# A change to a kernel

A Trainium2 kernel in raw Bass. Each change is traced through the code before it is run; then its result is given, and at the end why.

## The inputs

From the reference program:

~~~python
D_MODEL = 1024
BATCH = 1
SEQ = 256
DEPTH = 2
D_MIX = D_MODEL
D_FF = 2816
NSA_HEADS = 8
NSA_KV_GROUPS = 2
NSA_HEAD_DIM = 64
NSA_GROUP_SIZE = NSA_HEADS // NSA_KV_GROUPS
NSA_OUT = NSA_HEADS * NSA_HEAD_DIM
NSA_KV_DIM = NSA_KV_GROUPS * NSA_HEAD_DIM
CMP_BLOCK = 32
CMP_STRIDE = 16
SLC_BLOCK = 64
SLC_TOPK = 8
WINDOW = 512
Q_BLOCK = 128
POOL_WINDOWS = (2, 4, 8, 16)
POOL_GROUPS = 4
POOL_GROUP_DIM = 64
POOL_DIM = POOL_GROUPS * POOL_GROUP_DIM
GLA_HEADS = 4
GLA_KEY_DIM = 32
GLA_VAL_DIM = 64
GLA_GATE_RANK = 16
GLA_TAU = 16.0
GLA_CHUNK = 64
GLA_QK = GLA_HEADS * GLA_KEY_DIM
GLA_OUT = GLA_HEADS * GLA_VAL_DIM
IN_SPLITS = (NSA_OUT, NSA_KV_DIM, NSA_KV_DIM, NSA_KV_DIM, NSA_KV_DIM, NSA_KV_DIM, NSA_KV_DIM,
             3 * NSA_HEADS, POOL_DIM, GLA_QK, GLA_QK, GLA_OUT, GLA_GATE_RANK, GLA_OUT)
D_IN = NSA_OUT + 6 * NSA_KV_DIM + 3 * NSA_HEADS + POOL_DIM + 2 * GLA_QK + 2 * GLA_OUT + GLA_GATE_RANK
ALPHA = (2.0 * DEPTH) ** 0.25
LN_EPS = 1e-5
def setup_inputs(seed=0):
    out = dict(first_inputs(seed))
    for name, value in second_inputs(seed + 1).items():
        if name != "x":
            out[name + "_2"] = value
    return out
def setup_inputs(seed=0):
    import zlib
    import numpy as np
    out = dict(_drawn_inputs(seed))
    spreads = {}
    factors = {'cmp_pe': 3.684,
     'gla_ba': 3.363,
     'gla_norm_g': 3.501,
     'ada_b_2': 2.834,
     'ln_mix_b_2': 3.331,
     'ln_ffn_g_2': 8.388,
     'ln_ffn_b_2': 9.415,
     'mlstm_conv_b_2': 4.379,
     'mlstm_norm_w_2': 35.122,
     'mlstm_skip_2': 42.294,
     's5_lambda_re_2': 64.0,
     's5_lambda_im_2': 54.36,
     's5_b_re_2': 47.824,
     's5_b_im_2': 63.448,
     's5_c_re_2': 63.232,
     's5_c_im_2': 49.792,
     's5_log_dt_2': 40.752,
     's5_b_glu_2': 23.86,
     'ln_mix_g_2': 3.007}
    for name, (base, spread) in spreads.items():
        noise = np.random.default_rng([zlib.crc32(name.encode()), seed]).standard_normal(out[name].shape)
        drawn = base * np.exp(spread * noise) if base else spread * noise
        out[name] = __import__('jax').numpy.asarray(drawn.astype(out[name].dtype))
    for name, factor in factors.items():
        out[name] = (out[name] * factor).astype(out[name].dtype)
    return out
~~~

## The kernel

This version passes the check below. Parts that the changes do not touch are left out, as marked.

~~~python
from contextlib import ExitStack
import numpy as np
import concourse.bass as bass
from concourse import mybir
F32 = mybir.dt.float32
F32R = mybir.dt.float32r
U32 = mybir.dt.uint32
ALU = mybir.AluOpType
ACT = mybir.ActivationFunctionType
AX_X = mybir.AxisListType.X
P = 128
SEQ = 256
NT = SEQ // P
D = 1024
KD = D // P
DEPTH = 2
D_FF = 2816
CHUNK = 512
# ... lines 19 to 26 left out
HEADS, HD, GROUPS = 8, 64, 2
# ... lines 28 to 31 left out
GLA_H, GLA_K, GLA_V, GLA_CHUNK, GLA_TAU = 4, 32, 64, 64, 16.0
# ... lines 33 to 39 left out
ML_INNER, ML_HEADS, ML_CONV, QKV_BLOCK = 2 * D, 4, 4, 4
# ... lines 41 to 44 left out
EXPERTS = 8
# ... lines 46 to 48 left out
def shape_constants():
# ... lines 50 to 79 left out
    parts["experts"] = np.tile(np.arange(EXPERTS)[None, :], (P, 1))
    at, cols, start = {}, [], 0
    for name, a in parts.items():
        a = np.asarray(a, np.float32)
        at[name] = (start, a.shape[1])
        cols.append(a)
        start += a.shape[1]
    return at, np.ascontiguousarray(np.concatenate(cols, 1))
class Count:
    def __init__(self, sem):
        self.sem, self.value = sem, 0
# ... lines 91 to 97 left out
        self.sem, self.names = sem, list(names)
        self.at = {n: i + 1 for i, n in enumerate(self.names)}
# ... lines 100 to 105 left out
    def after(self, name, rep=0):
# ... lines 107 to 109 left out
        self.slot, self.landed, self.over, self.before = slot, landed, over, before
class Ring:
# ... lines 112 to 114 left out
    def take(self, slot=None, dmas=1, over=None):
        if slot is None:
            slot = self.next
            self.next = (slot + 1) % SLOTS
        self.landed[slot][0] += 16 * dmas
        if over is None:
            self.uses[slot] += 1
            over = self.freed[slot], self.uses[slot]
        before, self.over[slot] = self.over[slot], [over, over]
        return Panel(slot, self.landed[slot][0], over, [b for i, b in enumerate(before) if b is not None and b not in before[:i]])
    def take_place(self, place, over):
        slot, at = divmod(place, 2)
        self.landed[slot][at] += 16
        before, self.over[slot][at] = self.over[slot][at], over
# ... lines 129 to 131 left out
        self.place, self.landed, self.before = place, landed, before
# ... lines 133 to 145 left out
def build_program(nc, A, out, const_at, upto=None):
    stages = STAGES if upto is None else STAGES[:STAGES.index(upto) + 1]
    with ExitStack() as ctx:
        program(nc, A, out, const_at, stages, ctx)
def program(nc, A, out, const_at, stages, ctx):
    def sb(name, shape, dt=F32):
        return ctx.enter_context(nc.sbuf_tensor(name, shape, dt))
    def sem(name):
        return ctx.enter_context(nc.semaphore(name))
# ... lines 155 to 161 left out
    x = sb("x", [P, NT, D])
    lnp = sb("lnp", [P, 3, D])
# ... lines 164 to 182 left out
    router = sb("router", [P, KD, EXPERTS])
    mod_col = sb("mod_col", [P, DEPTH, 6, KD])
    gate_dram = nc.dram_tensor("gate_rows", [4, D], F32, kind="Internal").ap()
    ARENA = 18480
    places = (("ring", [P, SLOTS, SLOT]), ("tail", [P, HALF]), ("xT", [P, KD, SEQ]), ("z", [P, NT, D]), ("arena", [P, ARENA]))
    with ExitStack() as named:
        ring, tail, xT, z, arena = (named.enter_context(nc.sbuf_tensor(n, shape, F32)) for n, shape in places)
    ring_r, tail_r, xT_r, z_r, arena_r = (sb(n + "_r", shape, F32R) for n, shape in places)
    class Carve:
        def __init__(self, start=0, end=ARENA, of=None):
            self.at, self.end, self.of = start, end, arena if of is None else of
        def take(self, *dims, parts=P):
            n = int(np.prod(dims))
            v = self.of[0:parts, self.at:self.at + n]
            self.at += n
            assert self.at <= self.end, (self.at, self.end)
            if len(dims) == 1:
                return v
            names = "abcd"[:len(dims)]
            return v.rearrange(f"p ({' '.join(names)}) -> p {' '.join(names)}", **dict(zip(names[1:], dims[1:])))
    cv = Carve()
    cols_a_nat = cv.take(P)
    cols_b_nat = cv.take(P)
    lam_nat = cv.take(P, parts=96)
    dt_nat = cv.take(2, parts=96)
    pe_nat = cv.take(DEPTH * 2, 2, HD, parts=CMP_BLOCK)
    ring_landed = [sem(f"ring_landed{i}") for i in range(SLOTS + 1)]
    half_landed = [sem(f"half_landed{i}") for i in range(SLOTS - 1)]
    ring_freed = [sem(f"ring_freed{i}") for i in range(SLOTS + 1)]
    x_landed, consts_landed, params_landed = sem("x_landed"), sem("consts_landed"), sem("params_landed")
    params_clear = sem("params_clear")
    mix_params_landed, second_params_landed = sem("mix_params_landed"), sem("second_params_landed")
    param_rows = sem("param_rows")
    param_cols = sem("param_cols")
    param_ready = sem("param_ready")
    dve_step, act_step, pool_step = sem("dve_step"), sem("act_step"), sem("pool_step")
    lnp_landed = sem("lnp_landed")
    first_tile_done = sem("first_tile_done")
    acc_done = sem("acc_done")
    var_ready, std_ready = sem("var_ready"), sem("std_ready")
    x_ready = sem("x_ready")
    x_turned, xT_ready = sem("x_turned"), sem("xT_ready")
    upper_ready, lower_ready, halves_used = sem("upper_ready"), sem("lower_ready"), sem("halves_used")
    xh_ready, xl_ready = sem("xh_ready"), sem("xl_ready")
    act_ready, h_ready = sem("act_ready"), sem("h_ready")
    h_turned, hT_ready, hL_ready = sem("h_turned"), sem("hT_ready"), sem("hL_ready")
    ada_landed = [sem(f"ada_landed{j}") for j in range(2)]
    ada_ready, mod_done, mod_ready, gate_row_ready, gate_stored = (
        sem("ada_ready"), sem("mod_done"), sem("mod_ready"), sem("gate_row_ready"), sem("gate_stored"))
    b_landed, c_landed, bias_landed = sem("b_landed"), sem("c_landed"), sem("bias_landed")
    route_done, routed, route_exp = sem("route_done"), sem("routed"), sem("route_exp")
    chosen, ranked, over_ready = sem("chosen"), sem("ranked"), sem("over_ready")
    pick_ready, gathered, xg_ready = sem("pick_ready"), sem("gathered"), sem("xg_ready")
# ... lines 236 to 241 stand in the diff
    six = range(6)
    mixP = Events(sem("mix_pe"), ["ga", "gqk", "pre", "gv", "gr", "q0", "q1", "kdT", "at", "kskw", "dS", "vs", "vwgl", "kcvc",
                                  "gla0", "gla1", "s0", "s1", "cmp1", "t0", "t1", "v0", "s2", "v1", "s3", "cmp2", "sc",
                                  "t2", "u", "s4", "v2", "pool1", "t3", "pool2", "v3", "s5", "pcT", "oC", "t4", "oc0",
                                  "v4", "t5", "oc1", "wo0"])
    mixA = Events(sem("mix_act"), ["ga", "abs", "ex", "ln1", "eb", "enb", "ekd", "sr", "q0", "q1", "kdT", "kskw", "vs", "vw",
                                   "gates", "sq0", "sq1", "ss_std", "e0", "e1", "pT0", "pT1", "g1", "e2", "e3", "pT2",
                                   "pc_exp", "u", "pool1", "pT3", "e4", "pool2", "pcT", "oC", "oT0", "pT4", "e5", "pT5",
                                   "oT1"])
    mixV = Events(sem("mix_dve"), ["gqk", "gl_v", "gl_b", "gl_dd", "gv", "gl_kd", "at", "s_blk", "zc", "ss", "m0", "m1", "oC0",
                                   "oC1", "p0", "p1", "pT0", "pT1", "m2", "g1rep", "m3", "kcT", "vblk", "p2", "pc_bias",
                                   "pc_sub", "pT2", "p3", "pc", "m4", "pT3", "p4", "m5", "pT4", "p5", "pT5"])
    mixG = Events(sem("mix_pool"), ["zeros", "sr"])
    eight = range(8)
    turned = [f"{t}{i}" for t in range(NT) for i in range(4)]
    mlP = Events(sem("ml_pe"), [f"in{j}" for j in range(9)] + ["reps"] + [f"in{j}" for j in range(9, 16)] +
                 ["gates", "v0", "v1", "gsel"] + [f"v{j}" for j in range(2, 8)] + ["F"] + [f"q{j}" for j in six] +
                 ["abc", "q6", "q7", "S0", "S1", "T0", "T1"] + [f"n{j}" for j in eight] + [f"h{i}" for i in turned] +
                 ["wo0", "wo1", "wo2"])
    mlA = Events(sem("ml_act"), ["up0", "up1", "xh0", "xh1"] + [n for j in eight for n in (f"up{j + 2}", f"in{j}")] +
                 [n for j in range(8, 16) for n in (f"up{j + 2}", f"in{j}", f"xc{j - 8}") if n not in ("up16", "up17")] +
                 ["parts", "abs", "ex", "ln1"] + [f"q{j}" for j in eight] +
                 ["E0", "E1", "em", "T0", "T1", "skip0", "hstd0", "skip1", "skip2", "skip3", "hstd1"])
    mlV = Events(sem("ml_dve"), ["lo0", "xl0", "xl1", "lo1", "bd_v", "spread"] +
                 [n for j in eight for n in (f"lo{j + 2}", f"conv{j}")] +
                 ["lo10", "gate_fold", "lo11", "qk_fold"] + [f"lo{j}" for j in range(12, 16)] + ["bd_q", "v0", "v1", "v2", "gts"] +
                 [f"v{j}" for j in range(3, 8)] +
                 ["logf", "diag", "am0", "am1", "m0", "m1", "sd0", "sd1", "mv0", "hn0", "hs00", "hs01", "hs02", "hs03",
                  "mv1", "hn1", "hs10", "hs11", "hs12", "hs13"])
    mlG = Events(sem("ml_pool"), ["zeros"] + [f"y{i}" for i in turned])
    S5_UNITS = 2 * KD
    def s5_pe_order():
        names = []
        for n in range(S5_UNITS + 4):
            if n < S5_UNITS:
# ... lines 277 to 347 left out
    def landed_half(pn, e=None):
        slot, at = divmod(pn.place, 2)
        n = pn.landed if e is None else e * STRIDE["landed"][slot][at] + pn.landed
        return (ring_landed, half_landed)[at][slot], n
    def place(pn, of=None):
        slot, at = divmod(pn.place, 2)
        return (ring if of is None else of)[:, slot, at * HALF:(at + 1) * HALF]
# ... lines 355 to 361 left out
    def load_half(sp, pn, src, e=None):
        if pn.before is not None:
            freed, n = pn.before
            sp.wait_ge(freed, n if e is None else e * FFN_HALVES + n)
# ... lines 366 to 396 left out
    def mix_params_sp(sp):
# ... lines 398 to 405 left out
        for i in range(2):
            half = slice(i * HD, (i + 1) * HD)
# ... lines 408 to 471 left out
    def modulate(eng, q, i):
# ... lines 473 to 475 left out
        for k in range(4):
            dst, src = xT[:, 4 * b + k, t * P:(t + 1) * P], psum[:, i, k * P:(k + 1) * P]
            scale, shift = (mod_col[:, l, 3 * w + v, 4 * b + k:4 * b + k + 1] for v in (1, 0))
            if eng is nc.scalar:
# ... lines 480 to 489 left out
    def split_xT_dve(dve, q, t):
        for b in range(2):
            i = 2 * t + b
            part = slice(4 * b, 4 * b + 4), slice(t * P, (t + 1) * P)
            dve.wait_ge(xT_ready, 4 * q + i + 1)
            dve.tensor_tensor(xT_r[:, part[0], part[1]], psum[:, i, :].rearrange("p (k n) -> p k n", k=4),
                              xh[:, t, part[0], :], ALU.subtract).then_inc(xl_ready, 1)
# ... lines 497 to 499 left out
    def split_u_dve(dve, n, t):
        part = slice(t * P, (t + 1) * P)
        dve.wait_ge(xh_ready, NT * n + t + 1)
        dve.tensor_tensor(xT_r[:, :, part], xT[:, :, part], xh[:, t, :, :], ALU.subtract).then_inc(xl_ready, 2)
# ... lines 504 to 522 left out
    def ln_dve(dve, step, m, source, ready, between=None, measured=None, own=None):
        half = m in (0, 2, 3, 5)
# ... lines 525 to 527 left out
        def residual(t):
            if own is not None:
# ... lines 530 to 539 left out
        def statistics(t):
            if own is None:
# ... lines 542 to 545 left out
        def center(t):
            dve.scalar_tensor_tensor(z[:, t, :], z[:, t, :], mv[:, t, 0:1], lnp[:, 0, :], ALU.subtract,
# ... lines 548 to 556 left out
        statistics(0)
        dve.wait_ge(lnp_landed, lnp_count(m))
        dve.wait_ge(var_ready, NT * m + 1)
        center(0)
        scale(0)
        if between is not None:
            between()
        dve.wait_ge(*ready[1])
        residual(1)
        statistics(1)
        if measured is not None:
            measured()
        dve.wait_ge(var_ready, NT * m + 2)
        center(1)
        scale(1)
    def ln_act(act, m, t):
        half = m in (0, 2, 3, 5)
        if m == 0 and t == 0:
            act.wait_ge(param_rows, 1)
        act.wait_ge(var_ready, NT * m + t + 1)
        act.activation(std[:, t:t + 1], mv[:, t, 1:2], ACT.Sqrt,
                       bias=eps[:, 0:1] if half else eps[:, 1:2]).then_inc(std_ready, 1)
    def acc(t, half=None):
        if half is None:
            return psum[:, 4 + 2 * t:6 + 2 * t, :].rearrange("p b n -> p (b n)")
        return psum[:, 4 + 2 * t + half, :]
    FFN_OF = {0: 0, 2: 1, 3: 2, 5: 3, 7: 4}
    cv = Carve(of=arena_r)
    hT = cv.take(FT, SEQ)
    hTl = cv.take(FT, SEQ)
    cv = Carve(cv.at)
    act_g = cv.take(2, CHUNK)
    h = cv.take(2, CHUNK)
    ada_acc = cv.take(CHUNK)
    ada_w = cv.take(2, KD, CHUNK // 2)
    ada_w_end = cv.at
# ... lines 593 to 600 stand in the diff
    cv = Carve(of=arena_r)
    hT_slots, hTl_slots = cv.take(FT, P), cv.take(FT, P)
    xg = cv.take(KD, P)
# ... lines 604 to 613 stand in the diff
            self.n = key if isinstance(key, int) else None
            runs = key if e is None else e + 5
            self.halves = runs * FFN_HALVES
            self.first = key * NG if e is None else e * (NC * tiles) + 5 * NG
            self.hT, self.hTl = (hT, hTl) if tiles == NT else (hT_slots, hTl_slots)
        def next(self):
            return Pass(self.key, self.tiles, self.e + 1)
        def x_parts(self, k, t):
            if self.tiles == 1:
                return xg[:, k, :], xgl[:, k, :]
            return xh[:, t, k, :], xT_r[:, k, t * P:(t + 1) * P]
        def h_parts(self, f, t):
            return self.hT[:, f, t * P:(t + 1) * P], self.hTl[:, f, t * P:(t + 1) * P]
        def banks(self, c, t):
            b = 2 * self.tiles * ((c + 1) % 2) + 2 * t
            return psum[:, b, :], psum[:, b + 1, :]
        def groups(self, c):
            return self.first + self.tiles * (c + 1)
        def before(self, g, lag=2):
            v = self.first + (g - lag + 1)
            return v if not isinstance(v, int) or v > 0 else None
    def half_of(i):
        if i < UP_HALVES:
            c, j = divmod(i, 4)
            return ("g", c, j) if j < (2 if c < NC - 1 else 1) else ("u", c, j - (2 if c < NC - 1 else 1))
        return "d", 2 * (i - UP_HALVES), 0
    def ffn_sp(sp, key, wg, wu, wd, e=None):
        for i in range(FFN_HALVES):
            kind, c, j = half_of(i)
            if kind == "d":
                src = rows(wd)[:, c:c + 2, :]
            else:
                c0, w = CHUNKS[c]
                k = slice(j * KD // 2, (j + 1) * KD // 2) if c < NC - 1 else slice(0, KD)
                src = rows(wg if kind == "g" else wu)[:, k, c0:c0 + w]
            load_half(sp, PN[key, i], src, e)
# ... lines 650 to 655 left out
    def ffn_pe(pe, r):
# ... lines 657 to 726 left out
        def last_halves():
            q = [q for q in FFN_OF if FFN_OF[q] == r.n][0]
            last = range(FFN_HALVES - UPPERS, FFN_HALVES)
            for t in range(tiles):
                for i in last:
# ... lines 732 to 734 left out
                    up_ = upper[i % UPPERS].rearrange("p (f n) -> p f n", n=D)
                    low = place(PN[key, i], ring_r).rearrange("p (f n) -> p f n", n=D)
                    for f in range(2):
                        if t == 1 and (i, f) == (FFN_HALVES - 1, 1):
                            turn_x(pe, q + 1, 0)
                        for half in range(2):
                            cols = slice(half * CHUNK, (half + 1) * CHUNK)
                            mm = three(acc(t, half), r.h_parts(f0 + f, t), up_[:, f, cols], low[:, f, cols],
# ... lines 743 to 747 left out
        def half_down(i):
# ... lines 749 to 751 left out
            up_ = upper[i % UPPERS].rearrange("p (f n) -> p f n", n=D)
            low = low.rearrange("p (f n) -> p f n", n=D)
# ... lines 754 to 758 left out
            for f, t, half in products:
                cols = slice(half * CHUNK, (half + 1) * CHUNK)
                mm = three(acc(t, half), r.h_parts(f, t), up_[:, f - f0, cols],
                           low[:, f - f0, cols], f == 0, f == FT - 1)
# ... lines 763 to 786 left out
        has_mod = r.n is not None and r.n < 4
        for i in range(FFN_HALVES):
            if i < UP_HALVES and i % 4 == 0:
                c = i // 4
                if tiles == NT and e is not None and c == 0:
# ... lines 792 to 801 left out
            if r.n is not None and i < 3:
                if i == 0:
                    opening()
            elif r.n is not None and i >= FFN_HALVES - UPPERS:
# ... lines 806 to 827 left out
    def upper_act(act, r, i):
        act.wait_ge(*landed_half(PN[r.key, i], r.e))
        before = PN[r.key, "upper"][i // 2].before if r.e is None and i < UPPERS else []
        if before and before[0][0] is not halves_used:
            for b in before:
                act.wait_ge(*b)
        elif r.e is not None or r.key * FFN_HALVES + i >= UPPERS:
            act.wait_ge(halves_used, r.halves + (i - UPPERS + 1))
        act.copy(upper[i % UPPERS], place(PN[r.key, i])).then_inc(upper_ready, 1)
    def lower_dve(dve, r, i):
        raw, low = place(PN[r.key, i]), place(PN[r.key, i], ring_r)
        dve.wait_ge(upper_ready, r.halves + (i + 1))
        dve.tensor_tensor(low, raw, upper[i % UPPERS], ALU.subtract).then_inc(lower_ready, 1)
# ... lines 841 to 846 left out
    def ffn_act(act, r):
        tiles = r.tiles
        def silu(c):
            w = CHUNKS[c][1]
            for t in range(tiles):
                g = tiles * c + t
                v = r.before(g)
                if v is not None:
# ... lines 855 to 864 left out
        for i in range(FFN_HALVES):
            if i + 2 < FFN_HALVES:
                if i > 0 or r.n is None:
                    upper_act(act, r, i + 2)
            elif r.e is not None:
                with act.If(r.e < EXPERTS - 1):
# ... lines 871 to 883 left out
    def ffn_dve(dve, step, r):
        tiles = r.tiles
        def hidden(c):
# ... lines 887 to 889 left out
            for t in range(tiles):
                g = tiles * c + t
                v = r.before(g)
                if v is not None:
# ... lines 894 to 897 left out
        def lower_h(c):
            nf = CHUNKS[c][1] // P
            for t in range(tiles):
                part = slice(4 * c, 4 * c + nf), slice(t * P, (t + 1) * P)
                dve.wait_ge(hT_ready, r.first + (tiles * c + t + 1))
                dve.tensor_tensor(r.hTl[:, part[0], part[1]],
                                  r.banks(c, t)[0][:, 0:nf * P].rearrange("p (f n) -> p f n", f=nf),
                                  r.hT[:, part[0], part[1]], ALU.subtract).then_inc(hL_ready, 1)
        has_mod = r.n is not None and r.n < 4
        for i in range(FFN_HALVES):
            if i == UP_HALVES - 1 and r.e is None:
                lower_h(NC - 2)
            if i + 2 < FFN_HALVES:
                if i > 0 or r.n is None:
                    lower_dve(dve, r, i + 2)
            elif r.e is not None:
                with dve.If(r.e < EXPERTS - 1):
                    lower_dve(dve, r.next(), i + 2 - FFN_HALVES)
            if i - 1 in GATE_END and GATE_END[i - 1] > 0 or i == UP_HALVES + 1:
                c = GATE_END[i - 1] - 1 if i - 1 in GATE_END else NC - 1
                if i != UP_HALVES - 1 or r.e is not None:
# ... lines 919 to 959 left out
        v, part = divmod(a, 2)
# ... lines 961 to 992 left out
    cv = Carve()
# ... lines 994 to 1026 left out
    cv = Carve(cv.at, of=arena_r)
# ... lines 1028 to 1031 left out
    def bank(i):
        return psum[:, i, :]
    def mix_sp(sp, l):
# ... lines 1035 to 1048 left out
        for i in range(2):
            pn = PN["mix", l, "out", i]
            cols = slice(i * CHUNK, (i + 1) * CHUNK)
            attended = A["w_out"][l][0:NSA, cols].rearrange("(g r d) n -> g d r n", g=GROUPS, r=REP)
            dst = panel(pn, KD, CHUNK)
            load_panel(sp, pn, [(dst[g * HD:(g + 1) * HD, 0:REP, :], attended[g]) for g in range(GROUPS)] +
                       [(dst[:, REP:KD, :], rows(A["w_out"][l])[:, REP:KD, cols])])
# ... lines 1056 to 1058 left out
    def group_rows(g):
        return slice(g * HD, (g + 1) * HD)
# ... lines 1061 to 1063 left out
    def mix_pe(pe, l, q):
# ... lines 1065 to 1102 left out
        def values(i):
# ... lines 1104 to 1106 left out
            cols = slice(r0 * P, (r0 + nr) * P)
            for kt in range(t + 1):
                for g in range(GROUPS):
                    from_ = g * CHUNK + kt * nr * P
                    mm = pe.matmul(bank(1 + 2 * t)[group_rows(g), cols], vv[:, b, kt, g * HD:(g + 1) * HD],
# ... lines 1112 to 1149 left out
        for t in range(NT):
            for hh in range(GLA_H):
                part = slice(hh * GLA_K, (hh + 1) * GLA_K)
# ... lines 1153 to 1160 left out
        for n, dst in enumerate((half(5, 1), half(4, 0), half(5, 0))):
            part = slice((n % 2) * GLA_CHUNK, (n % 2 + 1) * GLA_CHUNK)
# ... lines 1163 to 1175 left out
        for t in range(NT):
            dst = half(1 + 2 * t, 0)
            for n in (2 * t, 2 * t + 1):
                part = slice((n % 2) * GLA_CHUNK, (n % 2 + 1) * GLA_CHUNK)
# ... lines 1180 to 1360 left out
    def mix_dve(dve, step, l):
        def link(ins):
            ins.then_inc(*step.one())
            dve.wait_ge(*step.now())
# ... lines 1365 to 1372 left out
        link(dve.scalar_tensor_tensor(gl_min, gl_min, 0.0, gl_abs, ALU.min, ALU.subtract))
# ... lines 1374 to 1376 left out
        dve.tensor_tensor(gl_ekd.rearrange("p (n c) -> p n c", c=GLA_CHUNK),
                          b4[:, :, GLA_CHUNK - 1:GLA_CHUNK].to_broadcast([P, 4, GLA_CHUNK]), b4, ALU.subtract)\
# ... lines 1379 to 1394 left out
        for n, (of, first) in enumerate(((5, SEQ), (4, 0), (5, 0))):
            for hh in range(GLA_H):
                part, cols = slice(hh * GLA_K, (hh + 1) * GLA_K), slice(hh * GLA_V, (hh + 1) * GLA_V)
                dS = bank(of)[part, first:first + SEQ][:, cols]
                if n == 0:
                    ins = dve.tensor_copy(s_blk[part, 1, cols], dS)
                else:
                    ins = dve.scalar_tensor_tensor(s_blk[part, n + 1, cols], s_blk[part, n, cols],
# ... lines 1403 to 1421 left out
        gate = gates[:, :, :].rearrange("p t (g r b) -> p t b g r", b=3, g=GROUPS)
# ... lines 1423 to 1427 left out
        def probs(i):
# ... lines 1429 to 1433 left out
            link(dve.tensor_tensor(w, w, gate[:, t, 1 + b, :, r0:r0 + nr], ALU.mult))
# ... lines 1435 to 1481 left out
        dve.tensor_tensor(pcf, pcf, pc_max.unsqueeze(2).to_broadcast([P, NT * HEADS, CMP_STRIDE]), ALU.subtract)\
# ... lines 1483 to 1493 left out
        link(dve.tensor_tensor(each, each, gate[:, :, 0, :, :], ALU.mult))
# ... lines 1495 to 1513 left out
    cv = Carve()
# ... lines 1515 to 1552 left out
    def mlstm_sp(sp):
# ... lines 1554 to 1557 left out
        for i in range(4):
            pn = PN["ml", "out", i]
            load_panel(sp, pn, [(panel(pn, 4, D), rows(A["mlstm_w_out_2"][0])[:, 4 * i:4 * i + 4, :])])
    ml_upper = [ring_r[:, 3, c0:c0 + HALF].rearrange("p (k n) -> p k n", k=KD) for c0 in (0, HALF)]
    ml_xh = tail_r[:, :].rearrange("p (k n) -> p k n", k=KD)
    def ml_half(j, of=None):
        w = (ring if of is None else of)[:, PN["ml", "in", j // 2].slot, :].rearrange("p (k n) -> p k n", k=KD)
# ... lines 1565 to 1574 left out
    def ml_lower_dve(dve, j):
        dve.wait_ge(*mlA.after(f"up{j}"))
        dve.tensor_tensor(ml_half(j, ring_r), ml_half(j), ml_upper[j % 2], ALU.subtract).then_inc(*mlV.inc(f"lo{j}"))
    def ml_split_act(act):
# ... lines 1579 to 1581 left out
        for b in range(2):
            part = slice(4 * b, 4 * b + 4)
            act.copy(ml_xh[:, part, :], xT[:, part, :]).then_inc(*mlA.inc(f"xh{b}"))
    def ml_split_dve(dve):
        for b in range(2):
            part = slice(4 * b, 4 * b + 4)
            dve.wait_ge(*mlA.after(f"xh{b}"))
            dve.tensor_tensor(xT_r[:, part, :], xT[:, part, :], ml_xh[:, part, :], ALU.subtract)\
               .then_inc(*mlV.inc(f"xl{b}"))
    def mlstm_pe(pe):
# ... lines 1592 to 1598 left out
        def repeat_rows():
            pe.wait_ge(second_params_landed, NSECOND[0])
            pe.wait_ge(*mlV.after("spread"))
# ... lines 1602 to 1607 left out
        for j in range(2 * NP2):
# ... lines 1609 to 1611 left out
            for i in range(2):
                cols, dst_i = slice(i * P, (i + 1) * P), dst[:, i * SEQ:(i + 1) * SEQ]
                for k in range(KD):
                    if j == 0 and i == 0 and k % 4 == 0:
                        pe.wait_ge(*mlA.after(f"xh{k // 4}"))
                    pe.matmul(dst_i, low[:, k, cols], ml_xh[:, k, :], start=k == 0, stop=False)
                    pe.matmul(dst_i, ml_upper[j % 2][:, k, cols], ml_xh[:, k, :], start=False, stop=False)
                for k in range(KD):
                    if j == 0 and i == 0 and k % 4 == 0:
                        pe.wait_ge(*mlV.after(f"xl{k // 4}"))
                    mm = pe.matmul(dst_i, ml_upper[j % 2][:, k, cols], xT_r[:, k, :], start=False, stop=k == KD - 1)
# ... lines 1623 to 1626 left out
        for which, src in enumerate((xc, xm)[::-1]):
            for ct in range(ML_T):
# ... lines 1629 to 1632 left out
                rows_ = slice(32 * (ct % 4), 32 * (ct % 4 + 1))
# ... lines 1634 to 1706 left out
        def mixed_out(t, i):
# ... lines 1708 to 1710 left out
            for k in range(4):
                for half in range(2):
                    mm = pe.matmul(ml_acc(t)[:, half * CHUNK:(half + 1) * CHUNK], xc[:, 4 * i + k, t * P:(t + 1) * P],
                                   panel(pn, 4, D)[:, k, half * CHUNK:(half + 1) * CHUNK],
# ... lines 1715 to 1780 left out
    def mlstm_dve(dve, step):
        bd_q, diag, sd, sdT = ml_scratch()
        def link(ins):
            ins.then_inc(*step.one())
            dve.wait_ge(*step.now())
# ... lines 1786 to 1797 left out
        ins.then_inc(*mlV.inc("spread"))
# ... lines 1799 to 1850 left out
        dve.scalar_tensor_tensor(logf[:, :, :], gts[:, :, ML_HEADS:], 0.0, logf[:, :, :], ALU.min, ALU.subtract)\
# ... lines 1852 to 1855 left out
        link(dve.tensor_tensor(ml_a[:, :, :], gts[:, :, 0:ML_HEADS], f_ps, ALU.subtract))
# ... lines 1857 to 1891 left out
        def normalized(t, ins):
# ... lines 1893 to 1898 left out
            for hh in range(ML_HEADS):
                ins = dve.tensor_scalar(hn[:, t, hh * ML_HD:(hh + 1) * ML_HD], bank(VALUE_BANKS[t * ML_HEADS + hh]),
                                        ml_mv[:, t, hh, 0:1], ml_rs[:, t, hh:hh + 1], ALU.subtract, ALU.mult)
# ... lines 1902 to 1921 left out
    def mlstm_pool(pool, step):
        pool.memset(gate_fold[:, :, :, :], 0.0).then_inc(*mlG.inc("zeros"))
        for t in range(NT):
            for i in range(4):
                pool.wait_ge(*mlV.after(f"hs{t}{i}"))
                own = slice(4 * i, 4 * i + 4), slice(t * P, (t + 1) * P)
# ... lines 1928 to 1931 left out
    cv = Carve()
# ... lines 1933 to 1937 left out
    phase = Carve(y_end).take(QUAD, SEQ)
    sig = arena[:, 2048:4096].rearrange("p (i n) -> p i n", n=CHUNK)
    glu_xh = arena_r[:, 0:2048].rearrange("p (k n) -> p k n", n=SEQ)
    glu_hi = [arena_r[:, c0:c0 + HALF].rearrange("p (k n) -> p k n", n=CHUNK) for c0 in (10240, 4096, 6144, 8192)]
    glu_ones = arena_r[0:1, 17000:17000 + P]
    bias_hi, bias_low = tail_r[0:1, :], arena_r[0:1, y_end - HALF:y_end]
    y_row = y_sum[:, :, :].rearrange("p t d -> p (t d)")
# ... lines 1945 to 1950 left out
    cv = Carve(ada_w_end)
# ... lines 1952 to 1955 left out
        for i, part in enumerate(("re", "im")):
# ... lines 1957 to 1967 left out
    def s5_discrete_dve(dve, step):
        def link(ins):
            ins.then_inc(*step.one())
            dve.wait_ge(*step.now())
# ... lines 1972 to 1974 left out
        link(dve.tensor_scalar(l_t2, l_t1, ROUND, ROUND, ALU.add, ALU.subtract))
        dve.tensor_tensor(turn, l_t1, l_t2, ALU.subtract).then_inc(*s5V.inc("turn"))
# ... lines 1977 to 1982 left out
        link(dve.tensor_scalar(l_cos, l_cos, 1.0, None, ALU.subtract))
        link(dve.tensor_tensor(l_sin, l_sin, l_mag, ALU.mult))
        for out_, p_, q_, op in ((l_kr, l_re, l_im, ALU.add), (l_ki, l_im, l_re, ALU.subtract)):
# ... lines 1986 to 1989 left out
            else:
                link(dve.tensor_tensor(out_, l_t2, l_t1, ALU.subtract))
            link(dve.tensor_tensor(out_, out_, l_den, ALU.mult))
    def s5_scale_b_dve(dve, step):
        def link(ins):
            ins.then_inc(*step.one())
            dve.wait_ge(*step.now())
# ... lines 1997 to 1999 left out
        for part in range(2):
            dve.tensor_tensor(b_t1, kr, b_nat[:, part, :, :], ALU.mult)
            link(dve.tensor_tensor(b_t2, ki, b_nat[:, 1 - part, :, :], ALU.mult))
            link(dve.tensor_tensor(b_t1, b_t1, b_t2, ALU.add if part else ALU.subtract))
# ... lines 2004 to 2012 left out
    def s5_unit(n):
        k, u = divmod(n, 2)
        return k, rot[:, k % 2, :, 2 * u:2 * u + 2, :], slice(2 * u, 2 * u + 2)
    def both(r):
        return r.unsqueeze(1).to_broadcast([P, 2, 2, SEQ])
    def s5_sp(sp):
        sp.wait_ge(*s5P.after("bt3"))
        for i, part in enumerate(("re", "im")):
# ... lines 2021 to 2026 left out
        for i in range(4):
            h_, value = divmod(i, 2)
            c0 = (1 - value) * D + h_ * CHUNK
# ... lines 2030 to 2045 left out
    def s5_act(act, step):
# ... lines 2047 to 2063 left out
        def place_c(k):
# ... lines 2065 to 2069 left out
            for g in range(2):
                own = slice(g * S5_P, (g + 1) * S5_P)
# ... lines 2072 to 2104 left out
    def gelu(act, half):
        k1 = KD // 2 * (half + 1)
        act.wait_ge(*s5V.after(f"y{k1 - 1}"))
        part = slice(k1 - KD // 2, k1)
# ... lines 2109 to 2113 left out
    def glu_place(i, of):
        pn = PN["s5", "glu", i // 2]
        return of[:, pn.slot, (i % 2) * HALF:(i % 2 + 1) * HALF].rearrange("p (k n) -> p k n", n=CHUNK)
    def glu_high(i):
        return glu_hi[2 * (i // 2 % 2) + i % 2]
    def glu_upper_act(act, i, freed):
        if freed is not None:
# ... lines 2121 to 2123 left out
    def glu_lower_dve(dve, i):
        dve.wait_ge(*s5A.after(f"up{i}"))
        dve.tensor_tensor(glu_place(i, ring_r), glu_place(i, ring), glu_high(i), ALU.subtract).then_inc(*s5V.inc(f"low{i}"))
    def gate_sig(act, h_, t):
        act.wait_ge(*s5P.after(f"gate{h_}{t}"))
        act.wait_ge(*s5G.after(f"x{S5_UNITS - 1}"))
        act.activation(sig[:, 2 * h_ + t, :], bank(4 * h_ + 2 * t + 1), ACT.Sigmoid).then_inc(*s5A.inc(f"sig{h_}{t}"))
    def s5_dve(dve, step):
# ... lines 2132 to 2136 left out
        def angle(k):
            dve.wait_ge(*s5A.after(f"phase{k}"))
            dve.scalar_tensor_tensor(phase, whole, ROUND, phase, ALU.subtract, ALU.subtract).then_inc(*s5V.inc(f"angle{k}"))
# ... lines 2140 to 2142 left out
        for n in range(S5_UNITS):
# ... lines 2144 to 2155 left out
            dve.tensor_tensor(bu[:, 0, :, :], by_cos[:, 1, :, :], bu[:, 0, :, :], ALU.subtract).then_inc(*s5V.inc(f"in{n}"))
# ... lines 2157 to 2169 left out
        def low_x(half):
            part = slice(KD // 2 * half, KD // 2 * (half + 1))
            dve.wait_ge(*s5A.after(f"xh{half}"))
            dve.tensor_tensor(xT_r[:, part, :], xT[:, part, :], glu_xh[:, part, :], ALU.subtract).then_inc(*s5V.inc(f"xl{half}"))
# ... lines 2174 to 2179 left out
        dve.tensor_tensor(bias_low, z_row[0:1, :], bias_hi, ALU.subtract).then_inc(*s5V.inc("bias_low"))
# ... lines 2181 to 2187 left out
    def gated_dve(dve, step, h_, t):
        def link(ins):
            ins.then_inc(*step.one())
            dve.wait_ge(*step.now())
        cols = slice(h_ * CHUNK, (h_ + 1) * CHUNK)
        gate, total = sig[:, 2 * h_ + t, :], z[:, t, cols]
        dve.wait_ge(*s5A.after(f"sig{h_}{t}"))
        link(dve.tensor_tensor(gate, gate, lnp[:, 2, cols], ALU.mult))
        dve.wait_ge(*s5P.after(f"val{h_}{t}"))
        link(dve.tensor_tensor(total, bank(4 * h_ + 2 * t), gate, ALU.mult))
        link(dve.scalar_tensor_tensor(total, x[:, t, cols], ALPHA, total, ALU.mult, ALU.add))
# ... lines 2199 to 2208 left out
    def s5_pe(pe):
        _, prods = s5_states()
        def outputs(k):
# ... lines 2212 to 2215 left out
            for i, v in enumerate((0, 1, 1, 2)):
                for j in range(QUAD):
                    own_rows = slice(32 * j, 32 * j + 32)
# ... lines 2219 to 2229 left out
        def inputs(n):
# ... lines 2231 to 2233 left out
            for j in (2 * u, 2 * u + 1):
                own_rows = slice(32 * j, 32 * j + 32)
# ... lines 2236 to 2247 left out
        def value(p, t, half, x_low, w_low, first=False):
            of = xT_r if x_low else glu_xh
            w = glu_place(2 * p + half, ring_r) if w_low else glu_high(2 * p + half)
            for k in range(KD // 2):
                pe.matmul(glu_sum(p, t), of[:, KD // 2 * half + k, t * P:(t + 1) * P], w[:, k, :],
                          start=first and k == 0, stop=False)
        def biased(p, t):
            h_, is_value = divmod(p, 2)
            c0 = (1 - is_value) * D + h_ * CHUNK
            pe.wait_ge(*s5V.after("bias_low"))
            pe.matmul(glu_sum(p, t), glu_ones, bias_hi[:, c0:c0 + CHUNK], start=False, stop=False)
            pe.matmul(glu_sum(p, t), glu_ones, bias_low[:, c0:c0 + CHUNK], start=False, stop=True)\
              .then_inc(*s5P.inc(f"{('gate', 'val')[is_value]}{h_}{t}"))
# ... lines 2261 to 2289 left out
                for half in range(2):
                    pe.wait_ge(*s5V.after(f"low{2 * p + half}"))
                    value(p, t, half, False, True)
                biased(p, t)
    r_logit, r_rest, r_eq, r_one, r_two, r_sel, r_cum = (route[:, :, 8 * i:8 * i + 8] for i in range(7))
    r_v1, r_v2, r_at, r_e, r_w1, r_w2, r_total = (route[:, :, 64 + i:65 + i] for i in range(7))
    r_rank = route[:, :, 72:72 + EXPERTS + 1]
    wide = [P, NT, EXPERTS]
    def route_pe(pe, q):
        pe.wait_ge(second_params_landed, NSECOND[0])
        for t in range(NT):
            if t > 0:
                turn_x(pe, q, t)
            pe.wait_ge(xT_ready, 4 * q + 2 * (t + 1))
            for k in range(KD):
                mm = pe.matmul(bank(4 + t)[:, 0:EXPERTS], xT[:, k, t * P:(t + 1) * P], router[:, k, :],
                               start=k == 0, stop=k == KD - 1)
        mm.then_inc(route_done, 1)
        pe.wait_ge(chosen, 1)
        pe.matmul(bank(6)[:, 0:EXPERTS], const("upto"), r_sel[:, 0, :], start=True, stop=True)
        pe.matmul(bank(6)[:, EXPERTS:2 * EXPERTS], ones, r_sel[:, 0, :], start=True, stop=False)
        pe.matmul(bank(6)[:, EXPERTS:2 * EXPERTS], const("upto"), r_sel[:, 1, :], start=False, stop=True)
        for t in range(NT):
            mm = pe.matmul(bank(6)[:, 2 * EXPERTS:3 * EXPERTS], ones, r_sel[:, t, :], start=t == 0, stop=t == NT - 1)
        mm.then_inc(ranked, 1)
    def route_act(act):
        act.wait_ge(routed, 1)
        act.activation(r_e, r_e, ACT.Exp).then_inc(route_exp, 1)
    def route_dve(dve, step):
        def link(ins):
            ins.then_inc(*step.one())
            dve.wait_ge(*step.now())
        def largest(values, v, one):
            link(dve.tensor_reduce(v, values, AX_X, ALU.max))
            link(dve.tensor_tensor(r_eq, values, v.to_broadcast(wide), ALU.is_ge))
            link(dve.scalar_tensor_tensor(r_eq, numbers, -float(EXPERTS), r_eq, ALU.add, ALU.mult))
# ... lines 2326 to 2333 stand in the diff
        for t in range(NT):
            ins = dve.tensor_copy(r_logit[:, t, :], bank(4 + t)[:, 0:EXPERTS])
        link(ins)
        largest(r_logit, r_v1, r_one)
        link(dve.scalar_tensor_tensor(r_rest, r_one, -3e38, r_logit, ALU.mult, ALU.add))
        largest(r_rest, r_v2, r_two)
        dve.tensor_tensor(r_e, r_v2, r_v1, ALU.subtract).then_inc(routed, 1)
        dve.tensor_tensor(r_sel, r_one, r_two, ALU.add).then_inc(chosen, 1)
        dve.wait_ge(ranked, 1)
        dve.wait_ge(chosen, 1)
        counts = bank(6)[:, 0:2 * EXPERTS].rearrange("p (t e) -> p t e", t=NT)
        link(dve.tensor_tensor(r_cum, counts, r_sel, ALU.mult))
        link(dve.tensor_scalar(r_rank[:, :, 0:EXPERTS], r_cum, 1.0, None, ALU.subtract))
        link(dve.tensor_reduce(r_total[:, 0, :], bank(6)[:, 2 * EXPERTS:3 * EXPERTS], AX_X, ALU.max))
        dve.tensor_scalar(over[:, :], r_total[0:1, 0, :], float(P), None, ALU.is_gt).then_inc(over_ready, 1)
        pick_dve(dve, 0)
        dve.wait_ge(route_exp, 1)
        link(dve.tensor_scalar(r_w1, r_e, 1.0, None, ALU.add))
        link(dve.reciprocal(r_w1, r_w1))
        link(dve.tensor_tensor(r_w2, r_e, r_w1, ALU.mult))
        dve.tensor_tensor(r_one, r_one, r_w1.to_broadcast(wide), ALU.mult)
        link(dve.tensor_tensor(r_two, r_two, r_w2.to_broadcast(wide), ALU.mult))
        dve.tensor_tensor(expert_gate[:, :, :], r_one, r_two, ALU.add).then_inc(moe_added, 1)
        dve.wait_ge(moe_added, 1)
    def slots_used_up(eng):
        eng.wait_ge(over_ready, 1)
        return eng.value_load(over[0:1, 0:1], min_val=0, max_val=1)
    def pick_dve(dve, e):
        slots = const("steps")[:, 0:P]
        for t in range(NT):
            rank = r_rank[:, t, e:e + 1] if isinstance(e, int) else r_rank[:, t, bass.ds(e, 1)]
            ins = dve.tensor_scalar(pick[:, t, :], slots, rank, None, ALU.is_equal)
        ins.then_inc(pick_ready, 1)
# ... lines 2367 to 2374 stand in the diff
        if not isinstance(e, int):
            pe.wait_ge(spread_copied, e)
        for k in range(KD):
            for t in range(NT):
                mm = pe.matmul(bank(6 + k // 4)[:, (k % 4) * P:(k % 4 + 1) * P], x[:, t, k * P:(k + 1) * P], pick[:, t, :],
                               start=t == 0, stop=t == NT - 1)
        mm.then_inc(gathered, 1)
    def gathered_dve(dve, e):
        dve.wait_ge(gathered, e + 1)
        for k in range(KD):
            ins = dve.tensor_scalar(xu[:, k, :], bank(6 + k // 4)[:, (k % 4) * P:(k % 4 + 1) * P],
                                    mod_col[:, 1, 4, k:k + 1], mod_col[:, 1, 3, k:k + 1], ALU.mult, ALU.add)
        ins.then_inc(xu_ready, 1)
    def gathered_act(act, e):
        act.wait_ge(xu_ready, e + 1)
        act.copy(xg[:, :, :], xu[:, :, :]).then_inc(xgh_ready, 1)
    def gathered_lower_dve(dve, e):
# ... lines 2392 to 2409 stand in the diff
        for t in range(NT):
            mm = pe.transpose(bank(6)[:, t * P:(t + 1) * P], spread[:, t, :], ident)
        mm.then_inc(spread_turned, 1)
    def copy_spread(act, e):
        act.wait_ge(spread_turned, e + 1)
        act.copy(scatter, bank(6)[:, 0:NT * P]).then_inc(spread_copied, 1)
    def expert_pe(pe, e):
        pe.wait_ge(xg_ready, e + 1)
        ffn_pe(pe, Pass("moe", 1, e))
    def last_scatter_pe(pe):
        pe.wait_ge(xg_ready, EXPERTS + 1)
        for half in range(2):
            scatter_pe(pe, EXPERTS, half)
    def expert_act(act, e):
        r = Pass("moe", 1, e)
        ffn_act(act, r)
        for half in range(2):
            act.wait_ge(*((half_done, e + 1) if half == 0 else (halves_used, r.halves + FFN_HALVES)))
            act.copy(y_part[:, half * 512:(half + 1) * 512], acc(0, half)).then_inc(half_copied, 1)
    def expert_dve(dve, step, e):
        r = Pass("moe", 1, e)
        spread_dve(dve, e)
# ... lines 2432 to 2437 stand in the diff
        for t in range(NT):
            ins = dve.scalar_tensor_tensor(y_sum[:, t, :], acc(t), expert_gate[:, t, bass.ds(e, 1)], y_sum[:, t, :],
                                           ALU.mult, ALU.add)
        ins.then_inc(moe_added, 1)
        dve.wait_ge(moe_added, e + 2)
    ACC_READY = {0: (halves_used, FFN_HALVES), 1: (acc_done, 1), 2: (halves_used, 2 * FFN_HALVES),
                 3: (halves_used, 3 * FFN_HALVES), 4: (acc_done, 2), 5: (halves_used, 4 * FFN_HALVES), 6: (acc_done, 3),
                 7: (halves_used, 5 * FFN_HALVES)}
    SUMS = {"mix": mix_acc, "mls": ml_acc}
    LAST_Q = max([int(s[2:]) + 1 for s in stages if s.startswith("ln")], default=0)
    def ffn_weights(n):
        if n < 4:
            return A["ffn_wg"][n // 2, n % 2], A["ffn_wu"][n // 2, n % 2], A["ffn_wd"][n // 2, n % 2]
        return A["ffn_w13_2"][0][:, 0:D_FF], A["ffn_w13_2"][0][:, D_FF:2 * D_FF], A["ffn_w2_2"][0]
    block = ctx.enter_context(nc.Block())
    @block.sync
    def _(sp):
        start_sp(sp)
        for st in stages:
            if st.startswith("ffn"):
                ffn_sp(sp, int(st[3:]), *ffn_weights(int(st[3:])))
            elif st.startswith("mix"):
                mix_sp(sp, int(st[3:]))
            elif st == "mlstm":
                mlstm_sp(sp)
            elif st == "s5":
                s5_sp(sp)
            elif st == "moe":
                for slot in range(3):
                    for b in MOE_BEFORE[slot]:
                        sp.wait_ge(*b)
                with sp.Fori(0, EXPERTS) as e:
                    w13 = A["moe_w13_2"][0, e]
                    ffn_sp(sp, "moe", w13[:, 0:D_FF], w13[:, D_FF:2 * D_FF], A["moe_w2_2"][0, e], e)
        sp.wait_ge(x_ready, NT * LAST_Q)
        sp.dma_start(out.rearrange("b (t p) d -> p (b t) d", p=P), x[:, :, :]).then_inc(out_stored, 16)
# ... lines 2474 to 2496 left out
    def _(act):
# ... lines 2498 to 2501 left out
        for st, earlier, later in zip(stages, [""] + stages, stages[1:] + [""]):
# ... lines 2503 to 2554 left out
            elif st == "moe":
# ... lines 2556 to 2558 left out
                with act.If(slots_used_up(act) < 1):
                    gathered_act(act, 0)
                    with act.Fori(0, EXPERTS) as e:
                        expert_act(act, e)
                with act.Else():
                    for t in range(NT):
                        split_u_act(act, 1, t)
                    with act.Fori(0, EXPERTS) as e:
                        ffn_act(act, Pass("moe", NT, e))
    @block.vector
    def _(dve):
        step = Count(dve_step)
        start_dve(dve)
        for st, earlier, later in zip(stages, [""] + stages, stages[1:] + [""]):
# ... lines 2573 to 2582 left out
            elif st.startswith("ln"):
                m = int(st[2:])
                if later.startswith("ffn"):
# ... lines 2586 to 2594 left out
                    ln_dve(dve, step, m, SUMS.get(earlier[:3], acc), [(first_tile_done, m + 1), ACC_READY[m]],
# ... lines 2596 to 2602 left out
                elif m in ACC_READY:
                    ln_dve(dve, step, m, acc, [(first_tile_done, m + 1), ACC_READY[m]])
                elif m == 8:
                    ln_dve(dve, step, m, None, [s5V.after("low7")] * NT, own=lambda t: gated_dve(dve, step, 1, t))
                else:
                    ln_dve(dve, step, m, lambda t: y_sum[:, t, :], [(moe_added, EXPERTS + 2)] * NT)
# ... lines 2609 to 2622 left out
            elif st == "moe":
                route_dve(dve, step)
                ffn_begin_dve(dve, Pass("moe", 1, 0))
                with dve.If(slots_used_up(dve) < 1):
                    gathered_dve(dve, 0)
                    gathered_lower_dve(dve, 0)
                    with dve.Fori(0, EXPERTS) as e:
                        expert_dve(dve, step, e)
                    for half in range(2):
                        scattered_dve(dve, EXPERTS, half)
                with dve.Else():
                    for t in range(NT):
                        split_u_dve(dve, 1, t)
                    with dve.Fori(0, EXPERTS) as e:
                        ffn_dve(dve, step, Pass("moe", NT, e))
                        moe_add(dve, e)
                    dve.memset(r_rank, -1.0).then_inc(moe_added, 1)
    @block.tensor
    def _(pe):
        start_pe(pe)
        q = 0
        for st, earlier, later in zip(stages, [""] + stages, stages[1:] + [""]):
# ... lines 2645 to 2663 left out
            elif st == "moe":
                route_pe(pe, q)
                with pe.If(slots_used_up(pe) < 1):
                    pe.wait_ge(over_ready, 1)
                    gather_pe(pe, 0)
                    with pe.Fori(0, EXPERTS) as e:
                        expert_pe(pe, e)
                    last_scatter_pe(pe)
                with pe.Else():
                    pe.wait_ge(xl_ready, 4 * 6)
                    with pe.Fori(0, EXPERTS) as e:
# ... lines 2675 to 2681 left out
def prepare(nc, inputs, upto=None):
# ... lines 2683 to 2687 left out
    out = nc.dram_tensor("out", (1, SEQ, D), F32, kind="ExternalOutput").ap()
# ... lines 2689 to 2697 left out
~~~

## The check

Each version is built for the chip and then run in the instruction-level simulator with its race detector on. The run must end, and the outputs must be finite and agree with the reference within bounds. A version can fail by a data race, a semaphore race, a deadlock, NaN or inf, wrong values, a read of memory that it has not written, or a refusal by the build. The simulator fills memory that was never written with NaN and refuses most reads of bytes that still belong to an earlier tile.

## Change 1, to the kernel above

~~~diff
--- before.py
+++ after.py
@@ -236,6 +236,7 @@
     xu_ready, xgh_ready = sem("xu_ready"), sem("xgh_ready")
     spread_ready, spread_turned, spread_copied = sem("spread_ready"), sem("spread_turned"), sem("spread_copied")
     half_done, half_copied, scattered = sem("half_done"), sem("half_copied"), sem("scattered")
+    half_lowered = sem("half_lowered")
     moe_added = sem("moe_added")
     out_stored = sem("out_stored")
     NPARAM, NMIX, NSECOND = [0], [0], [0]
@@ -593,8 +594,10 @@
     cv = Carve(ada_w_end - 2 * HALF)
     y_sum = cv.take(NT, D)
     y_end = cv.at
-    expert_gate = cv.take(NT, EXPERTS)
+    late_gate = cv.take(NT, EXPERTS + 1)
+    expert_gate = late_gate[:, :, 1:]
     route = cv.take(NT, 128)
+    y_low_at = cv.at
     gate_row = lnp[0:1, 2, :].rearrange("p (a n) -> p a n", a=2)
     xh = z_r[:, :, :].rearrange("p t (k n) -> p t k n", k=KD)
     upper = [ring_r[:, 3, 0:HALF], ring_r[:, 3, HALF:], tail_r[:, :]]
@@ -604,10 +607,13 @@
     xu = Carve(cv.at).take(KD, P)
     xgl = cv.take(KD, P)
     cv = Carve(cv.at)
-    scatter = cv.take(NT * P)
     pick = cv.take(NT, P)
     spread = cv.take(NT, P)
+    to_scatter = cv.at
+    cv = Carve(cv.at, of=arena_r)
+    scatter = cv.take(NT * P)
     y_part = cv.take(D)
+    y_low = Carve(y_low_at, of=arena_r).take(D)
     class Pass:
         def __init__(self, key, tiles=NT, e=None):
             self.key, self.tiles, self.e = key, tiles, e
@@ -2326,8 +2332,9 @@
             link(dve.tensor_reduce(r_at, r_eq, AX_X, ALU.min))
             link(dve.scalar_tensor_tensor(one, numbers, -float(EXPERTS), r_at.to_broadcast(wide), ALU.add, ALU.is_equal))
         numbers = const("experts").unsqueeze(1).to_broadcast(wide)
-        dve.memset(scatter, 0.0)
-        dve.memset(y_part, 0.0).then_inc(half_copied, 2)
+        dve.memset(late_gate[:, :, 0:1], 0.0)
+        dve.memset(arena[:, y_low_at:y_low_at + D], 0.0)
+        dve.memset(arena[:, to_scatter:to_scatter + NT * P + D], 0.0).then_inc(half_lowered, 2)
         dve.memset(y_sum[:, :, :], 0.0)
         dve.memset(r_rank, -1.0)
         dve.wait_ge(route_done, 1)
@@ -2367,8 +2374,7 @@
     def spread_dve(dve, e):
         slots = const("steps")[:, 0:P]
         for t in range(NT):
-            ins = dve.tensor_scalar(spread[:, t, :], slots, r_rank[:, t, bass.ds(e, 1)], expert_gate[:, t, bass.ds(e, 1)],
-                                    ALU.is_equal, ALU.mult)
+            ins = dve.tensor_scalar(spread[:, t, :], slots, r_rank[:, t, bass.ds(e, 1)], None, ALU.is_equal)
         ins.then_inc(spread_ready, 1)
     def gather_pe(pe, e):
         pe.wait_ge(pick_ready, e + 1)
@@ -2392,18 +2398,24 @@
         dve.wait_ge(xgh_ready, e + 1)
         dve.tensor_tensor(xgl[:, :, :], xu[:, :, :], xg[:, :, :], ALU.subtract).then_inc(xg_ready, 1)
     def scatter_pe(pe, e, half):
-        pe.wait_ge(half_copied, 2 * e + (half + 1))
-        for t in range(NT):
-            mm = pe.matmul(bank((6, 4)[half] + t), scatter[:, t * P:(t + 1) * P], y_part[:, half * 512:(half + 1) * 512],
-                           start=True, stop=True)
+        pe.wait_ge(half_lowered, 2 * e + (half + 1))
+        for t in range(NT):
+            for part in (y_part, y_low):
+                mm = pe.matmul(bank((6, 4)[half] + t), scatter[:, t * P:(t + 1) * P], part[:, half * 512:(half + 1) * 512],
+                               start=part is y_part, stop=part is y_low)
         mm.then_inc(scattered, 1)
     def scattered_dve(dve, e, half):
         dve.wait_ge(scattered, 2 * e + (half + 1))
         for t in range(NT):
             part = y_sum[:, t, half * 512:(half + 1) * 512]
-            ins = dve.tensor_tensor(part, part, bank((6, 4)[half] + t), ALU.add)
+            gate = late_gate[:, t, e:e + 1] if isinstance(e, int) else late_gate[:, t, bass.ds(e, 1)]
+            ins = dve.scalar_tensor_tensor(part, bank((6, 4)[half] + t), gate, part, ALU.mult, ALU.add)
         if half == 1:
             ins.then_inc(moe_added, 1)
+    def lower_y_dve(dve, e, half):
+        cols = slice(half * 512, (half + 1) * 512)
+        dve.wait_ge(half_copied, 2 * e + (half + 1))
+        dve.tensor_tensor(y_low[:, cols], acc(0, half), y_part[:, cols], ALU.subtract).then_inc(half_lowered, 1)
     def turn_spread(pe, e):
         pe.wait_ge(moe_added, e + 2)
         pe.wait_ge(spread_ready, e + 1)
@@ -2432,6 +2444,8 @@
         dve.wait_ge(gathered, e + 1)
         pick_dve(dve, e + 1)
         ffn_dve(dve, step, r)
+        for half in range(2):
+            lower_y_dve(dve, e, half)
         dve.wait_ge(moe_added, e + 2)
     def moe_add(dve, e):
         dve.wait_ge(halves_used, (e + 6) * FFN_HALVES)
~~~

### Trace

1. The hunks, in order.
- Hunk 1 adds semaphore `half_lowered`.
- Hunk 2 replaces `expert_gate` (16 floats) by `late_gate` `[P, 2, 9]`, with `expert_gate` its columns 1 to 8. `route` moves by 2 floats and `y_low_at` follows it.
- Hunk 3 moves `scatter` (256) behind `pick` and `spread`; `scatter` and `y_part` (1024) are now views of `arena_r` (F32R). It adds `y_low` (1024, `arena_r`) at `y_low_at`.
- Hunk 4 adds memsets of `late_gate[:, :, 0:1]`, of the `y_low` range and of the `scatter` plus `y_part` range, the last two through `arena` (F32). The increment by 2 moves from `half_copied` to `half_lowered`.
- Hunk 5 drops the gate from `spread`.
- Hunk 6 makes `scatter_pe` wait on `half_lowered` and run two matmuls per bank. `scattered_dve` multiplies by `late_gate`. `lower_y_dve` is new.
- Hunk 7 calls `lower_y_dve` twice after `ffn_dve` in `expert_dve`.

2. Do the counts agree? `half_copied` now starts at 0 and `expert_act` adds 1 per half, so it reaches 2e+1 and 2e+2 in expert e. `lower_y_dve(e, half)` waits `2 * e + (half + 1)`: 1, 2 for e = 0; 7, 8 for e = 3; 15, 16 for e = 7. These match. `half_lowered` is 2 after the memset and 2e+3, 2e+4 after expert e. `scatter_pe(e, half)` waits 2e+half+1: 1, 2 for e = 0, met by the memset; 3, 4 for e = 1, met by expert 0; 17, 18 for `EXPERTS`, met by expert 7. All increments come from DVE, as one ordered stream. No printed wait is left unmet. Any other user of `half_copied` inside `ffn_pe` would lie in lines left out.

3. Is the gate index right? `scatter_pe(pe, EXPERTS, half)` in `last_scatter_pe` shows that scatter number e carries the output of expert e−1. `late_gate[:, t, e]` is `expert_gate[:, t, e-1]`: e = 1 gives expert 0, e = 8 gives column 8, expert 7, inside the 9 columns. For e = 0 the column is the memset zero and the product is zero times zero. Bank partitions are tokens of tile t, as are the gate's partitions. Several `link` waits on DVE stand between the memset and the first read, and `dve.wait_ge(moe_added, 1)` follows the gate write. The `Else` path reads `expert_gate[:, t, bass.ds(e, 1)]`, still correct through the view.

4. Space. `ARENA = 18480`. With FT = 2816/128 = 22, `hT` and `hTl` take 11264, `act_g`, `h` and `ada_acc` take 2560, and `ada_w` takes 4096, so `ada_w_end` = 17920. `HALF` is 2048, from the `glu_hi` offsets 4096, 6144, 8192. `y_sum` runs 13824 to 15872, `late_gate` to 15890, `route` to 16146, and `y_low` 16146 to 17170, under 18480. The byte offset 64584 is a multiple of 4. The second carve: `hT_slots` and `hTl_slots` end at 5632, `xg` at 6656, `xgl` at 7680 (`xu` is carved over the same range), `pick` 7936, `spread` 8192, `scatter` 8448, `y_part` 9472. The total equals the old one and stays below `act_g` at 11264.

5. Do the new memsets hit live bytes? 16146 to 17170 lies in `ada_w` and covers `glu_ones` at 17000 to 17128. The final layer-norm call takes `y_sum` with `(moe_added, EXPERTS + 2)`, and m = 8 follows S5, so the MoE stage comes after S5. PE reads `glu_ones` in `biased`, whose last matmul increments `val`; `gated_dve` waits on `val{h_}{t}` before DVE reaches `route_dve`. That wait closes it. `cv = Carve(ada_w_end)` for S5 starts above 17170. The range 8192 to 9472 lay inside the old carve 7680 to 9472; the old memsets covered 7680 to 7936 and 8448 to 9472, so 8192 to 8448 is newly cleared early. It is `glu_hi[3]`, read by PE in `value` ahead of `biased`, and ordered by the same wait. `pick` and `spread` are written whole before use.

6. Names and dtypes. `arena` is allocated inside `named`, which closes before `arena_r` is allocated over the same place, so both names address the same bytes. The first scatter (e = 0) reads `scatter`, `y_part` and `y_low` as `arena_r` views, while their only writer so far is a memset through `arena`. This is a read under a name that did not write the bytes. It is also an F32R matmul operand produced by an F32 write. Whether the simulator's ownership check or the build refuses this, the Trainium skill does not say. In `lower_dve` the order is the reverse: an F32 read of `ring`, an F32R write, then an F32R read. The bytes are zero, so the value is right either way. The point stays open as a risk, with no printed line that makes it a failure.

7. Operand legality. `lower_y_dve` takes one PSUM input, `acc(0, half)`, and one SBUF input. `scalar_tensor_tensor(part, bank, gate, part, ...)` has one PSUM tensor, an SBUF pointer scalar and an SBUF tensor, all from partition 0. The Trainium skill, "PSUM — Partial Sum Buffer", allows VectorE one PSUM tensor input. Both matmul operands are F32R, with N = 512. `start=part is y_part` opens the group in its bank and `stop=part is y_low` ends it. `scatter` holds 0 or 1, exact after rounding.

8. PSUM order of the new read. `acc(0, 0)` is bank 4 and `acc(0, 1)` is bank 5. DVE reads bank 4 after `half_copied` 2e+1, when ACT has finished there. ACT may then read bank 5, a different bank. `scatter_pe` half 0 writes banks 6, 7 after 2e+3; half 1 writes banks 4, 5 after 2e+4, so after both DVE reads. Could expert e+1 write banks 4, 5 earlier? With `tiles` = 1, `banks(c, t)` gives banks 2, 3 or 0, 1. The down products into `acc(0)` need hidden values that DVE makes in the next trip, after `lower_y_dve`, and signals by semaphore. That chain orders them.

9. Deadlock from the new DVE wait? `half_copied` 2e+2 needs `halves_used` at `r.halves + FFN_HALVES`, which needs the lower halves and `hTl` of expert e. `ffn_dve` issues these before `lower_y_dve`. The trailing `moe_added` wait of e+2 is met by `scattered_dve(e, 1)`, whose call lies in lines left out; `turn_spread` waits on the same count and ACT copies within the trip, which places it inside trip e. No cycle appears.

10. SBUF order. `lower_y_dve` reads `y_part` after ACT's increment. It overwrites `y_low`, last read by scatter e on PE. The two waits above it imply `halves_used` or `half_done` of expert e, incremented by later matmuls; the Trainium skill, "TensorE: Matmul & The Clock Gate", states that matmuls complete in program order. ACT's next overwrite of `y_part` waits for expert e+1's products, which follow scatter e+1, itself behind `half_lowered`. At e = 0 only the third memset increments. The `y_low` memset is a separate instruction, but `expert_pe` first waits `xg_ready`, raised by DVE after many `link` waits, and `gather_pe` waits `pick_ready`. So the zeroes are complete before PE reads.

11. Values. `y_part` is the rounded upper part and `y_low` the remainder; the one-hot scatter sums both and the gate is applied in fp32. An unselected token has rank −1, a zero row in `spread`, and a zero gate.

12. Weighing. Counts, indices, space and bank order all close. The riskiest new access among those the code decides is DVE's read of banks 4 and 5 in `lower_y_dve`, closed by `dve.wait_ge(half_copied, 2 * e + (half + 1))` before it and `pe.wait_ge(half_lowered, 2 * e + (half + 1))` after it. The open risk is step 6, which would show as a build refusal or an ownership error. The forecast is a pass, held with moderate confidence.

Verdict before the run: it passes the check (chance of passing: 57 in 100).

### Result

The version read memory that it had not written, or went out of bounds.

~~~text
RuntimeError: Attempt to read data for sbuf tensor arena_r (id: 39) accessed memory that's potentially conflicting with
  - arena (line 189, 
~~~

## Trying a fix

Step 6 found it: the refused `arena_r` read fits the first scatter's operands, zeroed through `arena`; the cut message names no operand. Zeros must be written through `scatter`, `y_part` and `y_low`; an F32R-output subtract, as in `lower_dve`, gives matmul its producer too.

~~~diff
--- before.py
+++ after.py
@@ -610,5 +610,4 @@
     pick = cv.take(NT, P)
     spread = cv.take(NT, P)
-    to_scatter = cv.at
     cv = Carve(cv.at, of=arena_r)
     scatter = cv.take(NT * P)
@@ -2334,7 +2333,8 @@
         numbers = const("experts").unsqueeze(1).to_broadcast(wide)
         dve.memset(late_gate[:, :, 0:1], 0.0)
-        dve.memset(arena[:, y_low_at:y_low_at + D], 0.0)
-        dve.memset(arena[:, to_scatter:to_scatter + NT * P + D], 0.0).then_inc(half_lowered, 2)
-        dve.memset(y_sum[:, :, :], 0.0)
+        link(dve.memset(y_sum[:, :, :], 0.0))
+        dve.tensor_tensor(y_low, y_sum[:, 0, :], y_sum[:, 1, :], ALU.subtract)
+        dve.tensor_tensor(scatter, y_sum[:, 0, 0:NT * P], y_sum[:, 1, 0:NT * P], ALU.subtract)
+        dve.tensor_tensor(y_part, y_sum[:, 0, :], y_sum[:, 1, :], ALU.subtract).then_inc(half_lowered, 2)
         dve.memset(r_rank, -1.0)
         dve.wait_ge(route_done, 1)
~~~

All three scatter operands are now written and read through `arena_r`, and `link` completes the `y_sum` zeros before the subtractions read them. Spaces and the `half_lowered` counts stay as they were. The added `link` takes its count from `step`. What remains is a second fault hidden behind the refusal, such as a left-out wait that still counts `half_copied` from 2. A pass is likely. Chance of passing: 77 in 100.

The patched version passed the check.

The pass confirms that zeros written through the reader's name end the refusal; the patched version was not run on a chip. The patch only quiets the check: the same bytes get the same zeros as before, now through the name that PE reads. It keeps the whole change. The added `link` makes DVE wait for the `y_sum` memset, which the subtractions need. The forecast's left-out wait on `half_copied` was a guess, and no such fault showed. No other printed place needs the same repair.

## Why change 1 failed

The check's own text gives the rule: most reads are refused where the bytes still belong to an earlier tile. In the passing kernel `scatter` and `y_part` were `arena` views, cleared and read under one name; the change moved the reads to `arena_r` and kept the clearing in `arena`. By the code, the bytes were written and ordered before PE's read, so only the checker objects (not run on a chip).

The trace in hindsight. Step 6 found the fault: "This is a read under a name that did not write the bytes." It then left it: "The point stays open as a risk, with no printed line that makes it a failure." It asked the Trainium skill for the rule and did not turn to the printed check, which states it.

The step listed the accesses of `lower_dve` correctly but drew no rule from them. `xu` and `xgl` share 6656 to 7680 in the same way: each is written under its own name before it is read. The new memsets broke that pattern, and the patched version restores it.

Step 12 named step 6 as the open risk, a possible ownership error, yet set it apart from what the code decides and forecast a pass, though that read is met on every schedule of the gathered path.

To carry over. When a change moves a buffer to the other of two tensors allocated over the same SBUF bytes, check for each read that the last write of its bytes, a clearing memset included, went through the name that the read uses; the simulator refuses most reads otherwise, whatever the bytes hold.
